# A change to a kernel

A Trainium2 kernel in raw Bass. Each change is traced through the code before it is run; then its result is given, and at the end why.

## The inputs

From the reference program:

~~~python
D_MODEL = 1024
BATCH = 1
SEQ = 256
DEPTH = 1
HEAD_DIM = 64
NSA_HEADS = D_MODEL // (2 * HEAD_DIM)
NSA_KV_GROUPS = max(1, NSA_HEADS // 4)
NSA_HPG = NSA_HEADS // NSA_KV_GROUPS
NSA_CMP_LEN = 32
NSA_CMP_STRIDE = 16
NSA_CMP_HID = 128
NSA_SEL_BLOCK = 64
NSA_SEL_TOP = 16
NSA_WINDOW = 512
NSA_Q_CHUNK = 64
MOBA_HEADS = D_MODEL // (2 * HEAD_DIM)
MOBA_BLOCK = 256
MOBA_TOP = 3
MOBA_Q_CHUNK = 32
N_EXPERTS = 32
TOP_K = 4
D_FF = 1024
SWIGLU_LIMIT = 7.0
SWIGLU_ALPHA = 1.702
MOE_BLOCK = 128
EPS = 1e-6
NEG = -1e30
FORCE_SCORE = 1e4
NSA_W = NSA_HEADS * HEAD_DIM
NSA_KV_W = NSA_KV_GROUPS * HEAD_DIM
MOBA_W = MOBA_HEADS * HEAD_DIM
MIX_W = NSA_W + MOBA_W
IN_WIDTHS = (NSA_W, NSA_KV_W, NSA_KV_W, NSA_KV_W, NSA_KV_W, NSA_KV_W, NSA_KV_W,
             3 * NSA_HEADS, MOBA_W, MOBA_W, MOBA_W)
IN_W = sum(IN_WIDTHS)
_gather_blocks = jax.vmap(jax.vmap(lambda blocks, idx: blocks[idx]))
DEPTH_2 = 2
N_META = 16
N_MIXERS = 2
SB_HEADS = 16
Q_BLOCK = 128
LRU_BLOCKS = 8
def setup_inputs(seed=0):
    out = dict(first_inputs(seed))
    for name, value in second_inputs(seed + 1).items():
        if name != "x":
            out[name + "_2"] = value
    return out
def setup_inputs(seed=0):
    import zlib
    import numpy as np
    out = dict(_drawn_inputs(seed))
    spreads = {}
    factors = {'ada_b': 2.932,
     'ln1_g': 8.0,
     'ln2_g': 4.435,
     'nsa_q_gain': 8.0,
     'nsa_k_gain': 8.0,
     'nsa_cmp_pos': 3.545,
     'moba_q_gain': 8.0,
     'moba_k_gain': 8.0,
     'router_b': 3.46,
     'exp_b1': 8.0,
     'exp_b2': 42.502,
     'norm_mix_2': 3.074,
     'lru_conv_b_2': 49.584,
     'lru_b_rg_2': 200.0,
     'lru_b_ig_2': 163.539,
     'norm_final_2': 23.533,
     'norm_mlp_2': 6.531}
    for name, (base, spread) in spreads.items():
        noise = np.random.default_rng([zlib.crc32(name.encode()), seed]).standard_normal(out[name].shape)
        drawn = base * np.exp(spread * noise) if base else spread * noise
        out[name] = jnp.asarray(drawn.astype(out[name].dtype))
    for name, factor in factors.items():
        out[name] = (out[name] * factor).astype(out[name].dtype)
    return out
~~~

## The kernel

This version passes the check below. Parts that the changes do not touch are left out, as marked.

~~~python
from contextlib import ExitStack
import numpy as np
import concourse.bass as bass
from concourse import mybir
F32 = mybir.dt.float32
BF16 = mybir.dt.bfloat16
I32 = mybir.dt.int32
ALU = mybir.AluOpType
ACT = mybir.ActivationFunctionType
AX = mybir.AxisListType
ds = bass.ds
P = 128
D = 1024
C = D // P
T = 256
META = 16
TT = META + T
DH = 64
EXPERTS = 32
# ... lines 20 to 22 left out
FF = 1024
# ... lines 24 to 28 left out
RING = 4
SLOT = 4096
ARENA = 32544
IN_CHUNKS = [(0, 512), (512, 512), (1024, 280), (1304, 512), (1816, 512), (2328, 512)]
IN_W = 2840
Z_KC, Z_VC, Z_KS, Z_VS, Z_KW, Z_VW, Z_G, Z_QM, Z_KM, Z_VM = 512, 640, 768, 896, 1024, 1152, 1280, 1304, 1816, 2328
HEAD_NORMS = {0: (0, 8, 0), 1: (Z_KS, 2, 8), 2: (Z_KW, 2, 10), 3: (Z_QM, 8, 12), 4: (Z_KM, 8, 20)}
HEAD_STATS = 28
A_LOADS = ([("ada", 0, k) for k in range(4)]
           + [("in", 0, c) for c in range(6)] + [("cmp", 0, 0)]
           + [("ada", group, k) for group in (1, 2) for k in range(4)] + [("wout", 0, h) for h in range(2)])
A_CMP, A_N = A_LOADS.index(("cmp", 0, 0)), len(A_LOADS)
MOD_BANK, MOD_TURN_BANK = (6, 7, 7), (5, 7, 7)
B_LOADS = ([("qkv", 0, c) for c in range(6)] + [("wo", 0, c) for c in range(2)]
           + [("up", 0, c) for c in range(8)] + [("down", 0, c) for c in range(8)]
           + [("lin", 0, c) for c in range(3)] + [("gates", 0, 0), ("lin", 0, 3)] + [("lout", 0, c) for c in range(2)]
           + [("up", 1, c) for c in range(8)] + [("down", 1, c) for c in range(8)])
# ... lines 46 to 52 stand in the diff
PC_CONVB, PC_BRG, PC_BIG, PC_LAM, PC_NMIX, PC_NMLP, PC_NFIN, PC_GAIN, PC_POS = 128, 136, 144, 152, 160, 176, 192, 200, 204
PARAM_ROWS = (104, 108)
PARAMS = ([("ada_b", 8, 48), ("ln1_g", 56, 8), ("ln2_g", 64, 8), ("lru_conv_w_2", 72, 32)],
          [("lru_conv_b_2", 0, 8), ("lru_b_rg_2", 8, 8), ("lru_b_ig_2", 16, 8), ("lru_lambda_2", 24, 8),
           ("norm_mix_2", 32, 16), ("norm_mlp_2", 48, 16), ("norm_final_2", 64, 8),
           ("nsa_cmp_pos", 76, 32)])
GAINS = ("nsa_q_gain", "nsa_k_gain", "moba_q_gain", "moba_k_gain")
M_SH1, M_SC1, M_G1, M_SH2, M_SC2, M_G2 = 0, 8, 16, 24, 32, 40
N_QKV, N_WO, N_UP0, N_DOWN0, N_LIN, N_GIN, N_GATE, N_LOUT, N_UP1, N_DOWN1 = 0, 24, 32, 64, 72, 80, 81, 104, 112, 144
N_GIN1 = N_GATE + 16
UNITS = 12
TOKEN_BANKS = (6, 7, 2, 3)
SCORES = 768
def slot_amounts(loads, first, amount):
    amount, out = list(amount), []
    for n, (kind, *_) in enumerate(loads):
        r = (first + n) % RING
# ... lines 70 to 72 left out
A_AT, A_AMOUNT = slot_amounts(A_LOADS, 0, [0] * RING)
B_AT, _ = slot_amounts(B_LOADS, A_N, [n + 16 * EXPERTS for n in A_AMOUNT])
# ... lines 75 to 78 left out
def pass_freed(p, part):
    return ("w1_parts", p * 4 + (part + 1)) if part < 4 else ("w2_parts", p * 2 + (part - 3))
# ... lines 81 to 99 left out
    def link(self, ins):
        ins.then_inc(self.sem, 1)
        self.n += 1
        self.eng.wait_ge(self.sem, self.base + self.n)
class Area:
    def __init__(self, arena, at=0):
        self.arena, self.at = arena, at
    def take(self, *shape, dt=F32):
        size = int(np.prod(shape))
        words = size if dt in (F32, I32) else (size + 1) // 2
        part = self.arena[:, self.at:self.at + words]
        self.at += words
        assert self.at <= ARENA, self.at
        if dt != F32:
            part = part.bitcast(dt)
        names = "abcd"[:len(shape)]
        if len(shape) > 1:
            part = part.rearrange(f"p ({' '.join(names)}) -> p {' '.join(names)}",
                                  **{n: s for n, s in zip(names[1:], shape[1:])})
        return part
class Memory:
    def __init__(self, nc, ctx):
        def sb(name, shape, dt=F32):
            return ctx.enter_context(nc.sbuf_tensor(name, shape, dt))
        self.ring = sb("ring", [P, RING, SLOT])
# ... lines 125 to 127 left out
        self.rstd = sb("rstd", [P, TT])
# ... lines 129 to 139 left out
        self.lasts = sb("lasts", [1, EXPERTS], I32)
        self.ps = ctx.enter_context(nc.psum_tensor("ps", [P, 8, 512], F32))
        arena = sb("arena", [P, ARENA])
        a = Area(arena)
        self.x_tok = a.take(2, D)
        self.meta_tok = a.take(D)
# ... lines 146 to 166 left out
        self.zsq = a.take(2, 512)
        self.ss = a.take(2, HEAD_STATS)
        self.hroot = a.take(2, HEAD_STATS)
        self.hrstd = a.take(2, HEAD_STATS)
        self.gates = a.take(2, 24)
        self.twice = a.take(2, 4, P)
        self.hid = a.take(P)
        self.hid2 = a.take(P)
        self.hidT = a.take(P)
        self.cw2 = a.take(2, DH)
        self.kcn = a.take(2, DH)
        self.kcz = a.take(2, 16)
        self.cstat = a.take(8)
        self.cs = a.take(16, 16)
        self.ce = a.take(16, 16)
        self.cmx = a.take(4, 16)
        self.fac = a.take(3, 8)
# ... lines 184 to 189 stand in the diff
        self.sh_logit = a.take(EXPERTS)
        self.part = a.take(T)
        self.sh_row = a.take(512)
        self.diag = self.zsq.rearrange("p t (a d) -> p (t a) d", a=4)
        self.rw_sh = self.twice.rearrange("p t g d -> p (t g d)")[:, 0:C * EXPERTS].rearrange("p (c e) -> p c e", c=C)
        self.blk = Area(arena).take(2, 16, CAP)
        a = Area(arena)
        self.scores = a.take(2, SCORES)
        self.probs12 = a.take(2, SCORES)
        assert a.at <= early_end
        def spare(tile):
            return tile[:].rearrange("p c t -> p (c t)")
        self.g, self.lin, self.sg, self.act = (spare(self.sq)[:, 512 * n:512 * n + 512] for n in range(4))
        self.sel = spare(self.sq)[:, 2048:2176].rearrange("p (t n) -> p t n", t=2)
        self.actq, self.y = (spare(self.hn)[:, 512 * n:512 * n + 512] for n in range(2))
        self.aT = spare(self.hn)[:, 1024:1536].rearrange("p (q n) -> p q n", q=4)
        self.selz = spare(self.hn)[:, 1536:2048].rearrange("p (t n) -> p t n", t=2)
        self.wT = self.root[:, 16:272].rearrange("p (t n) -> p t n", t=2)
        a = Area(arena)
# ... lines 209 to 217 stand in the diff
        self.marked = a.take(2, 36)
        self.top8 = a.take(2, 8)
        self.repl = a.take(2, 8)
        self.pick = a.take(2, EXPERTS)
        self.ew = a.take(2, EXPERTS)
        self.nbig = a.take(2)
        self.gsum = a.take(2)
        self.upper = a.take(P)
        self.key = a.take(2, CHUNKS * EXPERTS)
        self.wt = a.take(2, CHUNKS * EXPERTS)
        self.plan = a.take(6, EXPERTS)
        self.column = a.take(2)
        self.rowno = a.take(1)
        self.slots = a.take(P)
        self.selw = a.take(2, P)
# ... lines 233 to 243 stand in the diff
        self.bv = a.take(C, TT)
        self.vtok = a.take(3, D)
        self.bO = a.take(C, TT)
        self.za = a.take(3, 2, 432)
        self.sp = a.take(2, 2, 432)
        self.w = a.take(2, 2, 432)
        self.lower = a.take(P)
        self.mones = a.take(P)
        self.bmask = a.take(432, dt=BF16)
        self.identb = a.take(P, dt=BF16)
        a = Area(arena)
        self.mlp = a.take(32, TT)
        self.relu = a.take(8, TT)
        a = Area(arena)
        self.gx = a.take(C, TT)
        self.g3 = a.take(C, TT)
        self.rec = a.take(C, TT + 4)
# ... lines 261 to 268 left out
        self.out_tok = Area(arena).take(2, D)
# ... lines 270 to 272 left out
c_loaded x_loaded p0_loaded p1_loaded router_loaded bias_loaded
# ... lines 274 to 276 left out
z_done z_copied doubled heads_ssq heads_root heads_normed gates_ready
turned turned_act turned_dve
cmp_hidden cmp_tanh_in cmp_tanh cmp_gelu cmp_hidT_done cmp_hidT cmp_kv_done cmp_kroot_in cmp_kroot
cmp_k_ready cmp_kT_done cmp_kT cmp_scored cmp_exp_in cmp_exp cmp_probs
scored  maxed exped factored scaled flipped flipped_dve flipped_act o_parts o_copied
diag_ready sh_in_ready sh_made sh_read
wout_done x1_ready x1_squared x1_summed parts_done part_ready
logits_done top_ready gate_exp picked weights_ready ranks_done w_turned w_placed h2_turned h2_placed
pool_moe routed split_ready
sel_ready gathered he_ready he_turned hTe_ready selt_done selz_ready selw_ready planned plan_turned w1_parts u_read g_ready sg_ready
a_ready a_turned aT_ready w2_parts y_ready scattered added
acc_turned x2_ready
b_root b_rstd b_squared b_summed_up b_h_ready b_relu
chunk_done down_parts chunk_dve v_turned v_placed b_consts
b_scored b_clamped b_exp b_ln b_sp b_summed b_w b_o_done b_o_copied
mlp_ready
gate_squared gate_tanh_in gate_tanh u_ready r_ready lam_in lam_out a_in a_exp mult_in mult_root lru_y
final_turned out_ready_dve out_ready_act out_stored
""".split()
class Signals:
# ... lines 297 to 303 stand in the diff
def program_sync(nc, sp, m, s, a):
    def slot(n):
        return m.ring[:, n, :]
    def source(kind, layer, c):
        if kind == "ada":
            src = a["ada_w"][0, 2 * P * c:2 * P * (c + 1), 2048 * layer:2048 * (layer + 1)]
            return [(slice(0, P), 4096, 2048, src.rearrange("(k p) n -> p k n", p=P))]
        if kind == "in":
            c0, w = IN_CHUNKS[c]
            return [(slice(0, P), 8 * w, w, a["w_in"][0, :, c0:c0 + w].rearrange("(k p) n -> p k n", p=P))]
        if kind == "cmp":
            return [(slice(0, P), 4096, P, a["nsa_cmp_w1"][0].rearrange("v (k p) n -> p (v k) n", p=P))]
        if kind == "wout":
            src = a["w_out"][0].rearrange("(b h i d) n -> b h d i n", b=2, h=2, i=4)
            return [(slice(64 * h, 64 * h + 64), 2048, 512, src[b, h, :, :, 512 * c:512 * c + 512])
                    for h in range(2) for b in range(2)]
        if kind == "gates":
            return [(slice(0, P), 1024, P, a[name][0].rearrange("n i j -> i n j"))
                    for name in ("lru_w_rg_2", "lru_w_ig_2")]
        if kind == "down":
            half, group = c // 4, c % 4
            src = a["mlp_w_down_2"][layer, D * group:D * (group + 1), 512 * half:512 * half + 512]
        else:
# ... lines 327 to 330 left out
            src = a[name][layer, :, 512 * c:512 * c + 512]
        return [(slice(0, P), 4096, 512, src.rearrange("(k p) n -> p k n", p=P))]
    def load(n, load_of, sem):
        for q, (rows, words, width, src) in enumerate(source(*load_of)):
            at = words * (q % 2)
            dst = m.ring[rows, n, at:at + words].rearrange("p (k n) -> p k n", n=width)
            sp.dma_start(dst, src).then_inc(sem, 16)
    def wait_for(signal):
        name, value = signal
        sp.wait_ge(s[name], value)
    def rows_of(name):
        src = a[name]
        while len(src.shape) > 1:
            names = "abcd"[:len(src.shape)]
            src = src.rearrange(f"{' '.join(names)} -> ({' '.join(names)})")
        return src.rearrange("(r p) -> r p", p=P)
    def small_parameters(n):
        for name, row, rows in PARAMS[n]:
            sp.dma_start(m.params[row:row + rows, n, :], rows_of(name)).then_inc(s[f"p{n}_loaded"], 16)
    sp.dma_start(m.params[0:C, 0, :], rows_of("c")).then_inc(s["c_loaded"], 16)
    sp.dma_start(m.x_tok, a["x"][0].rearrange("(t p) d -> p t d", p=P)).then_inc(s["x_loaded"], 16)
    for n, load_of in enumerate(A_LOADS):
# ... lines 353 to 358 stand in the diff
            small_parameters(1)
            for g, name in enumerate(GAINS):
                for h in range(2):
                    row = PC_GAIN - P + g
                    sp.dma_start(m.params[row:row + 1, 1, DH * h:DH * h + DH], a[name]).then_inc(s["p1_loaded"], 16)
            sp.dma_start(m.meta_tok[0:META, :], a["meta_tokens_2"]).then_inc(s["p1_loaded"], 16)
            sp.dma_start(m.rw[:], a["router_w"][0].rearrange("(k p) e -> p k e", p=P)).then_inc(s["router_loaded"], 16)
# ... lines 366 to 373 stand in the diff
            src = a["exp_w1"][0, ds(expert, 1), 2 * P * part:2 * P * (part + 1), :]
            sp.dma_start(m.ring[:, r, :], src.rearrange("e (p k) n -> p (e k n)", p=P)).then_inc(s.loaded[r], 16)
        else:
            src = a["exp_w2"][0, ds(expert, 1), 512 * (part - 4):512 * (part - 3), :]
            sp.dma_start(m.w2[:, part - 4, :],
                         src.rearrange("e (p k) n -> p (e k n)", p=P)).then_inc(s.w2_loaded[part - 4], 16)
    for part in range(PASS_LOADS):
        if part == 2:
            sp.wait_ge(s["o_copied"], 8)
            for j in range(len(HELD)):
                load_held(j)
# ... lines 385 to 390 stand in the diff
    passes = sp.value_load(m.passes[0:1, 0:1], min_val=EXPERTS, max_val=MAX_PASSES)
    def load_expert(expert, from_part=0):
        last = sp.value_load(m.lasts[0:1, ds(expert - 1, 1)], min_val=0, max_val=MAX_PASSES - 1)
        for part in range(from_part, PASS_LOADS):
# ... lines 395 to 406 stand in the diff
            wait_for(b_freed(n - RING))
        load(B_AT[n][0], load_of, s.loaded[B_AT[n][0]])
def program_gpsimd(nc, pool, m, s, a):
    g = nc.gpsimd
    chain = Chain(pool, s["pool_chain"])
    link = chain.link
    link(g.memset(m.ident[:], 0.0))
    link(g.affine_select(out=m.ident[:], in_=m.ident[:], pattern=[[-1, P]], compare_op=ALU.not_equal,
                         fill=1.0, base=0, channel_multiplier=1))
    link(g.memset(m.ones[:], 1.0))
    link(g.memset(m.eps[:], EPS))
    g.memset(m.kcz, 0.0).then_inc(s["ident_ready"], 1)
    g.memset(m.vcz, 0.0).then_inc(s["consts_ready"], 1)
    link(g.iota(m.dist[:, 0:P], pattern=[[-1, P]], base=0, channel_multiplier=1,
                allow_small_or_imprecise_dtypes=True))
    link(g.iota(m.dist[:, P:384], pattern=[[-1, 2 * P]], base=P, channel_multiplier=1,
                allow_small_or_imprecise_dtypes=True))
    link(g.affine_select(out=m.dist[:, 0:P], in_=m.dist[:, 0:P], pattern=[[-1, P]], compare_op=ALU.is_ge,
                         fill=FAR, base=0, channel_multiplier=1))
    link(g.affine_select(out=m.dist[:, P:384], in_=m.dist[:, P:384], pattern=[[-1, 2 * P]],
                         compare_op=ALU.is_ge, fill=FAR, base=P, channel_multiplier=1))
    link(g.iota(m.cdist, pattern=[[P, 2], [-16, 16]], base=-15, channel_multiplier=1,
                allow_small_or_imprecise_dtypes=True))
    link(g.tensor_scalar(m.cdist, m.cdist, -0.5, None, ALU.add))
    link(g.affine_select(out=m.cdist, in_=m.cdist, pattern=[[P, 2], [-16, 16]], compare_op=ALU.is_ge,
                         fill=FAR, base=-31, channel_multiplier=1))
    link(g.memset(m.cmask, 1.0))
    link(g.affine_select(out=m.cmask, in_=m.cmask, pattern=[[P, 2], [0, 8], [-16, 16]],
                         compare_op=ALU.is_ge, fill=0.0, base=-31, channel_multiplier=1))
    for i in range(4):
        for h in range(2):
            sl = slope(i + 4 * h)
            cb = m.cbias.rearrange("p (t i) h n -> p t i h n", t=2)[:, :, i, h, :]
            link(g.tensor_scalar(cb, m.cdist, -sl, None, ALU.mult))
            link(g.tensor_scalar(m.bias[:, i, 384 * h:384 * h + 256], m.dist[:, P:384], -sl, None, ALU.mult))
            link(g.tensor_scalar(m.bias[:, i, 384 * h + 256:384 * h + 384], m.dist[:, 0:P], -sl, None, ALU.mult))
    g.memset(m.cpz, 0.0).then_inc(s["consts_ready"], 1)
    pool.wait_ge(s["x_turned"], 5)
    g.memset(m.blk, 0.0).then_inc(s["doubled"], 1)
    pool.wait_ge(s["z_copied"], 4)
# ... lines 447 to 452 stand in the diff
            pool.wait_ge(s["mod_ready"], 2)
            g.tensor_tensor(m.diag, m.ident[:].unsqueeze(1).to_broadcast([P, C, P]),
                            m.modT[:, M_SH2:M_SH2 + C].unsqueeze(2).to_broadcast([P, C, P]),
                            ALU.mult).then_inc(s["diag_ready"], 1)
        pool.wait_ge(s["factored"], u + 1)
        pr = probs_of(m, u)
        fac = m.fac[:, u % 3, :]
        for at, n, f in ((0, 256, 0), (256, P, 2)):
            v = pr.rearrange("p (h k) -> p h k", h=2)[:, :, at:at + n]
            g.tensor_tensor(v, v, fac[:, f:f + 2].unsqueeze(2).to_broadcast([P, 2, n]),
                            ALU.mult).then_inc(s["scaled"], 1)
    pool.wait_ge(s["o_copied"], 8)
    g.memset(m.padded[:, :, EXPERTS:36], -3e38).then_inc(s["pool_moe"], 1)
    g.memset(m.repl, -3e38).then_inc(s["pool_moe"], 1)
    link(g.memset(m.upper, 1.0))
    link(g.affine_select(out=m.upper, in_=m.upper, pattern=[[1, P]], compare_op=ALU.is_gt, fill=0.0,
                         base=0, channel_multiplier=-1))
    link(g.iota(m.slots.rearrange("p (d n) -> p d n", d=2), pattern=[[0, 2], [1, CAP]], base=1,
                channel_multiplier=0, allow_small_or_imprecise_dtypes=True))
    link(g.iota(m.index, pattern=[[1, EXPERTS]], base=0, channel_multiplier=0,
                allow_small_or_imprecise_dtypes=True))
    link(g.iota(m.rowno, pattern=[[0, 1]], base=0, channel_multiplier=1,
                allow_small_or_imprecise_dtypes=True))
    link(g.memset(m.eye3, 1.0))
    link(g.memset(m.eye3[96:P, :], 0.0))
    for q in range(3):
        part = m.eye3[32 * q:32 * q + 32, :]
        link(g.affine_select(out=part, in_=part, pattern=[[-1, EXPERTS]], compare_op=ALU.is_equal,
# ... lines 481 to 515 stand in the diff
    link(g.memset(m.lower, -1.0))
    link(g.affine_select(out=m.lower, in_=m.lower, pattern=[[-1, P]], compare_op=ALU.is_ge, fill=0.0,
                         base=0, channel_multiplier=1))
    link(g.memset(m.mones, -1.0))
    link(g.memset(m.identb, 0.0))
    link(g.affine_select(out=m.identb, in_=m.identb, pattern=[[-1, P]], compare_op=ALU.not_equal,
                         fill=1.0, base=0, channel_multiplier=1))
    link(g.memset(m.bmask, 0.0))
    for at, n in ((0, TT), (TT, TT - P), (2 * TT - P, META)):
        part = m.bmask[:, at:at + n]
        link(g.affine_select(out=part, in_=part, pattern=[[1, n]], compare_op=ALU.is_gt, fill=NEG,
                             base=0, channel_multiplier=-1))
    link(g.memset(m.vtok[:, 2, :], 0.0))
    g.memset(m.za[:, 0, 0, 0:1], 0.0).then_inc(s["b_consts"], 1)
    def sum_squares(number, chunks):
        lo = first_token(number)
        for c in range(1, chunks):
# ... lines 533 to 545 left out
def program_tensor(nc, pe, m, s, a):
# ... lines 547 to 549 left out
    def a_slot(n):
        r, amount = A_AT[n]
        pe.wait_ge(s.loaded[r], amount)
        return m.ring[:, r, :]
    def b_slot(n):
        r, amount = B_AT[n]
        pe.wait_ge(s.loaded[r], amount)
        return m.ring[:, r, :].rearrange("p (k n) -> p k n", n=512)
    pe.wait_ge(s["ident_ready"], 1)
    def turn_params(out, n, rows):
        turn(out[:, 0:rows], m.params[0:rows, n, :], ident[0:rows, 0:rows]).then_inc(s["prm_turned"], 1)
# ... lines 561 to 575 left out
    def modulation_half(group, half):
        k, kk = half // 2, half % 2
        if group == 2 and half == 0:
            pe.wait_ge(s["mod_ready"], 2)
        w = a_slot(A_LOADS.index(("ada", group, k))).rearrange("p (k n) -> p k n", n=2048)
        for r in range(4):
            last = mm(bank(MOD_BANK[group])[32 * r:32 * r + 32, :], m.condR[:, half, :],
                      w[:, kk, 512 * r:512 * r + 512], start=(half == 0), stop=(half == 7))
# ... lines 584 to 591 left out
    for half in range(2):
        modulation_half(0, half)
# ... lines 594 to 596 left out
    for half in range(2, 8):
        modulation_half(0, half)
# ... lines 599 to 643 left out
    for n, at in enumerate((Z_KS, Z_KW)):
# ... lines 645 to 647 left out
    pe.wait_ge(s["doubled"], 3)
# ... lines 649 to 675 left out
        last = mm(bank(2)[0:64, 64 * v:64 * v + 64], m.hidT[:, 64 * v:64 * v + 64], m.cw2[:, v, :],
                  start=True, stop=True)
# ... lines 678 to 691 left out
    def score(u):
        q, i, _ = unit_of(u)
        b = 2 * (u % 2)
        keys, rows = keys_of(u), (slice(0, 64), slice(64, 128))
        for at, n, q0 in ((0, 256, P), (256, P, 0)):
            for h in range(2):
                last = mm(bank(b + h)[:, at:at + n], m.qT[rows[h], q, i, q0:q0 + P], keys[rows[h], 0:n],
# ... lines 699 to 711 left out
    def weigh(u):
# ... lines 713 to 715 left out
        rows = (slice(0, 64), slice(64, 128))
# ... lines 717 to 720 left out
        if branch == 0:
            for h in range(2):
                mm(out[rows[h], 0:T], m.vcz[:, h, :], pt[:, :, 3 * P:4 * P], start=True, stop=False)
        for h in range(2):
            mm(out[rows[h], 0:T], m.z[:, 0, vals[h]:vals[h] + DH], pt[:, h, 0:T],
               start=(branch is None), stop=False)
        for h in range(2):
            last = mm(out[rows[h], P:T], m.z[:, 1, vals[h]:vals[h] + DH], pt[:, h, T:T + P],
# ... lines 729 to 743 left out
    for u in range(UNITS + 3):
# ... lines 745 to 772 left out
        if u >= 3:
# ... lines 774 to 776 left out
            if o >= 1 and branch in (0, None):
                pe.wait_ge(s["o_copied"], o)
# ... lines 779 to 786 left out
    pe.wait_ge(s["o_copied"], 8)
# ... lines 788 to 803 left out
    def idle_products(count):
        for _ in range(count):
# ... lines 806 to 819 left out
        last = logit_parts(c)
# ... lines 821 to 826 left out
        last = mm(bank(3)[:, EXPERTS * t:EXPERTS * t + EXPERTS], m.part[:, P * t:P * t + P], m.eye4, start=True,
                  stop=True)
# ... lines 829 to 831 left out
    pe.wait_ge(s["pool_moe"], 3)
# ... lines 833 to 841 left out
    def turn_plan():
# ... lines 843 to 846 left out
        for t in range(2):
            last = turn(bank(4)[:, P * t:P * t + P], m.wtile[:, t, :], ident)
        last.then_inc(s["w_turned"], 1)
    def base():
        pe.wait_ge(s["w_placed"], 1)
        pe.wait_ge(s["bias_loaded"], 64)
        for n in range(4):
# ... lines 854 to 856 left out
            mm(bank(TOKEN_BANKS[n]), m.wT[:, t, :], m.b2[:, 512 * h:512 * h + 512], start=True,
# ... lines 858 to 868 left out
    def scatter(p, read):
        pe.wait_ge(s["y_ready"], p)
        pe.wait_ge(s["selz_ready"], p)
        for n in range(4):
            t, h = n // 2, n % 2
            rows = slice(64 * h, 64 * h + 64)
            if n == 2:
                pe.wait_ge(s["u_read"], read)
            mm(bank(TOKEN_BANKS[n]), m.selz[rows, h, P * t:P * t + P], m.y[rows, :], start=True,
# ... lines 878 to 883 left out
    pe.wait_ge(s["split_ready"], 1)
    def expert_pass(p, expert, first=False):
# ... lines 886 to 888 left out
        for part in range(2):
            for h in range(2):
                mm(bank(2 + part)[64 * h:64 * h + 64, :], m.hot,
                   m.b1parts[:, part, 512 * h:512 * h + 512], start=True, stop=False)
        for kk in range(4):
            r = (A_N + kk) % RING
            pe.wait_ge(s.loaded[r], expert * 16 + (A_AMOUNT[r] + 16))
            w = m.ring[:, r, :].rearrange("p (k n) -> p k n", n=2 * FF)
            for k in (2 * kk, 2 * kk + 1):
                lhs = m.hTe[:, k % 4, 64 * (k // 4):64 * (k // 4) + 64]
                for part in range(2):
                    for h in range(2):
                        at = FF * part + 512 * h
# ... lines 902 to 925 left out
        for half in range(2):
            pe.wait_ge(s.w2_loaded[half], expert * 16 + 16)
            w = m.w2[:, half, :].rearrange("p (k n) -> p k n", n=D)
            for q in range(4):
                for h in range(2):
                    last = mm(bank(5)[64 * h:64 * h + 64, :], m.aT[:, q, 64 * half:64 * half + 64],
                              w[:, q, 512 * h:512 * h + 512], start=(half == 0 and q == 0),
                              stop=(half == 1 and q == 3))
            last.then_inc(s["w2_parts"], 1)
    expert_pass(0, 0, first=True)
    passes = pe.value_load(m.passes[0:1, 0:1], min_val=EXPERTS, max_val=MAX_PASSES)
    with pe.Fori(1, passes) as p:
        expert_pass(p, pe.value_load(m.table[0:1, 1, ds(p, 1)], min_val=0, max_val=EXPERTS - 1))
# ... lines 939 to 974 left out
    for n in range(6):
        t, h = n // 2, n % 2
        rows = min(P, TT - P * t)
        for q in range(4):
            last = turn(bank(n)[0:rows, P * q:P * q + P], m.bv[:, 4 * h + q, P * t:P * t + rows], ident)
        last.then_inc(s["v_turned"], 1)
    pe.wait_ge(s["v_placed"], 6)
    def b_score(i):
        outs = [bank(2 * (i % 3) + h) for h in range(2)]
        rows = (slice(0, 64), slice(64, P))
        for h in range(2):
            mm(outs[h][:, 0:432], m.identb, m.bmask, start=True, stop=False, skip_group_check=True)
        for k0, keys, at in ((0, P, 0), (P, P, TT), (2 * P, META, 416)):
            for h in range(2):
                last = mm(outs[h][0:keys, at:at + TT - k0], m.bk[rows[h], i, k0:k0 + keys], m.bq[rows[h], i, k0:TT],
                          start=False, stop=False, skip_group_check=True)
        last.then_inc(s["b_scored"], 1)
    def b_accumulate(i):
        for h in range(2):
            out, sp = bank(2 * (i % 3) + h), m.sp[:, i % 2, h, :]
            mm(out[:, 0:432], m.lower, sp, start=False, stop=False, skip_group_check=True)
            mm(out[:, P:TT], m.mones, sp[:, TT:416], start=False, stop=False, skip_group_check=True)
            late = out[:, P:416].rearrange("p (b n) -> p b n", b=2)[:, :, P:TT - P]
            last = mm(late, m.mones, sp[:, 416:432].unsqueeze(1).to_broadcast([P, 2, META]), start=False, stop=True,
                      skip_group_check=True)
        last.then_inc(s["b_summed"], 1)
    def b_weigh(i):
        out = bank(6 + i % 2)
        for part, (q0, at) in enumerate(((0, 0), (P, TT), (2 * P, 416))):
# ... lines 1004 to 1024 left out
    def mlp(layer, n_up, n_down, l_up, l_down, norm_number, relu_before):
# ... lines 1026 to 1030 left out
        for half in range(2):
            for group in range(4):
                w = b_slot(l_down + 4 * half + group)
                for q in range(4):
                    for k in range(C):
                        f = C * group + k
                        if half == 0 and q == 0:
                            pe.wait_ge(s["mlp_ready"], 32 * layer + f + 1)
                        last = mm(bank(4 * half + q)[:, lo:TT], w[:, k, P * q:P * q + P], m.mlp[:, f, lo:TT],
# ... lines 1040 to 1044 left out
                if layer == 1 and half == 1 and group == 1:
# ... lines 1046 to 1070 left out
    gates = m.ring[:, r, 0:2048].rearrange("p (g n j) -> p g n j", g=2, n=8)
# ... lines 1072 to 1102 left out
        last = mm(bank(4 + t)[:, 0:1], m.sq[:, C - 1, META + P * t:META + P * t + P], m.ones[:, 0:1], start=False,
                  stop=True)
    last.then_inc(s["norm_summed"], 1)
GELU_A, GELU_B = 0.044715, 0.7978845608028654
def program_scalar(nc, act, m, s, a):
    f = nc.scalar.activation
    bank = m.bank
    def copy(dst, src, name, scale=1.0):
        f(dst, src, ACT.Copy, scale=scale).then_inc(s[name], 1)
# ... lines 1112 to 1121 left out
    f(m.root[:, 0:T], bank(7)[:, 0:T], ACT.Sqrt, bias=m.eps[:], scale=1.0 / D).then_inc(s["root_ready"], 1)
    for v in range(12):
# ... lines 1124 to 1126 left out
        dst, src = m.z[:, t, c0:c0 + w], bank(v % 4)[:, 0:w]
        if c in (0, 3, 4):
            dst = dst.rearrange("p (i h d) -> p i h d", h=2, i=4)
            src = src.rearrange("p (h i d) -> p i h d", h=2, i=4)
        copy(dst, src, "z_copied")
        if t == 1 and c in HEAD_NORMS:
            _, heads, s0 = HEAD_NORMS[c]
# ... lines 1134 to 1159 left out
    for u in range(UNITS + 4):
        if u >= 4:
            q, i, branch = unit_of(u - 4)
            if branch != 0:
                o = i if q == 0 else 4 + i
                act.wait_ge(s["o_parts"], u - 3)
                copy(m.OT[:, o, :], bank(6)[:, 0:T], "o_copied")
        if u < UNITS:
            act.wait_ge(s["maxed"], u + 1)
            if u >= 3:
                act.wait_ge(s["flipped"], 2 * (u - 2))
            sc, pr = m.scores[:, u % 2, :], probs_of(m, u)
            for q, (at, n) in enumerate(((0, 256), (384, 256), (256, P), (640, P))):
                last = f(pr[:, at:at + n], sc[:, at:at + n], ACT.Exp, bias=m.nmax[:, u % 3, q:q + 1], scale=-1.0,
                         accum_out=m.sums[:, u % 3, q:q + 1])
            last.then_inc(s["exped"], 1)
        if 2 <= u < UNITS + 2:
            n = u - 2
            width = 512 if unit_of(n)[2] == 0 else 384
            act.wait_ge(s["flipped"], 2 * n + 2)
# ... lines 1180 to 1190 stand in the diff
        for t in range(2):
            h2 = m.h2[:, t, 512 * half:512 * half + 512]
            copy(h2.rearrange("p (a k d) -> p a d k", a=2, k=2),
                 bank(4 + 2 * t + half).rearrange("p (a d k) -> p a d k", a=2, k=2), "h2_placed")
    for c in range(C):
        act.wait_ge(s["x1_ready"], c + 1)
        f(m.sq[:, c, META:TT], m.xT[:, c, META:TT], ACT.Square).then_inc(s["x1_squared"], 1)
        if c == 5:
            place_tokens(0)
    act.wait_ge(s["norm_summed"], 2)
    f(m.root[:, 0:2], m.ps[:, 1:3, 0], ACT.Sqrt, bias=m.eps[:], scale=1.0 / D).then_inc(s["root_ready"], 1)
    place_tokens(1)
    act.wait_ge(s["top_ready"], 1)
    for t in range(2):
        f(m.ew[:, t, :], m.padded[:, t, 0:EXPERTS], ACT.Exp, bias=m.nbig[:, t:t + 1]).then_inc(s["gate_exp"], 1)
    nc.scalar.preload_act_table(ACT.Sigmoid)
    def expert_pass(p):
# ... lines 1208 to 1218 left out
    passes = act.value_load(m.passes[0:1, 0:1], min_val=EXPERTS, max_val=MAX_PASSES)
    with act.Fori(1, passes) as p:
# ... lines 1221 to 1226 left out
    def root(number):
        lo = first_token(number)
        act.wait_ge(s["norm_summed"], 3 + number)
        f(m.root[:, lo:TT], bank(7)[:, lo:TT], ACT.Sqrt, bias=m.eps[:], scale=1.0 / D).then_inc(s["b_root"], 1)
# ... lines 1231 to 1271 left out
    for h in range(2):
        half = slice(4 * h, 4 * h + 4)
        act.wait_ge(s["a_in"], 4 * h + 4)
        f(m.am[:, half, :], m.la[:, half, :], ACT.Exp).then_inc(s["a_exp"], 1)
        act.wait_ge(s["a_exp"], 3 * h + 1)
        f(m.r[:, half, :], m.am[:, half, :], ACT.Square).then_inc(s["a_exp"], 1)
        f(m.th[:, half, :], m.la[:, half, :], ACT.Tanh).then_inc(s["a_exp"], 1)
    for h in range(2):
        half = slice(4 * h, 4 * h + 4)
        act.wait_ge(s["mult_in"], h + 1)
        f(m.th[:, half, :], m.th[:, half, :], ACT.Sqrt, scale=-1.0).then_inc(s["mult_root"], 1)
# ... lines 1283 to 1289 left out
    gate_square(slice(0, 4), 4)
    gate_square(4, 5)
    gate_tanh(slice(0, 4), 1)
# ... lines 1293 to 1304 left out
    f(m.root[:, 0:2], m.ps[:, 4:6, 0], ACT.Sqrt, bias=m.eps[:], scale=1.0 / D).then_inc(s["b_root"], 1)
    act.wait_ge(s["b_rstd"], 5)
    for t in range(2):
        act.wait_ge(s["final_turned"], C)
        copy(m.out_tok[:, t, 512:D], bank(2 * t + 1), "out_ready_act", scale=m.rstd[:, t:t + 1])
def program_vector(nc, dve, m, s, a):
# ... lines 1311 to 1313 left out
    link = chain.link
    def col(at, n=1):
# ... lines 1316 to 1329 left out
    def modulation(group):
        dve.wait_ge(s["mod_turned"], group + 1)
        src = bank(MOD_TURN_BANK[group]).rearrange("p (q r x) -> p r q x", q=4, r=4)[:, :, :, 0]
        dst = m.modT[:, 16 * group:16 * group + 16].rearrange("p (r q) -> p r q", r=4)
        bias = col(PC_ADAB + 16 * group, 16).rearrange("p (r q) -> p r q", r=4)
        v.tensor_tensor(dst, src, bias, ALU.add).then_inc(s["mod_ready"], 1)
# ... lines 1336 to 1338 left out
    link(v.reciprocal(m.rstd[:, 0:T], m.root[:, 0:T]))
    link(v.tensor_tensor(m.hn[:, :, META:TT], m.xT[:, :, META:TT], m.rstd[:, 0:T].unsqueeze(1).to_broadcast([P, C, T]),
# ... lines 1341 to 1355 left out
    for c, (at, heads, s0) in HEAD_NORMS.items():
# ... lines 1357 to 1373 left out
    def blocks(kv, b, n):
        dve.wait_ge(s["turned"], n + 1)
        dve.wait_ge(s["doubled"], 1)
        for g in range(2):
            for l in range(2):
                rows = slice(64 * l, 64 * l + 64)
                src = bank(b)[rows, 256 * g:256 * g + 256].rearrange("p (n k l) -> p k n l", k=8, l=2)
                for k0 in range(2):
                    pos = m.prm[rows, PC_POS + 16 * kv + 8 * k0:PC_POS + 16 * kv + 8 * k0 + 8]
                    last = v.tensor_tensor(m.blk[rows, kv, 8 * k0:8 * k0 + 8, 32 * g:32 * g + 15],
                                           src[:, :, k0:k0 + 15, l],
# ... lines 1385 to 1412 left out
    for h in range(2):
        rows = slice(64 * h, 64 * h + 64)
        last = v.tensor_scalar(m.kcz[rows, h, 0:15], bank(2)[rows, 256 + 32 * h:256 + 32 * h + 15],
                               m.prm[rows, PC_GAIN + 1:PC_GAIN + 2], None, ALU.mult)
# ... lines 1417 to 1421 left out
    v.tensor_tensor(m.cs, m.cs, m.cmx[:, 0, :].unsqueeze(2).to_broadcast([P, 16, 16]),
                    ALU.subtract).then_inc(s["cmp_exp_in"], 1)
# ... lines 1424 to 1435 left out
    for u in range(UNITS + 2):
# ... lines 1437 to 1452 left out
        if u < UNITS:
            _, i, _ = unit_of(u)
# ... lines 1455 to 1459 left out
            for q, (h, at, n) in enumerate(((0, 0, 256), (1, 0, 256), (0, 256, P), (1, 256, P))):
                cols = slice(384 * h + at, 384 * h + at + n)
# ... lines 1462 to 1507 left out
    link(v.reciprocal(m.rstd[:, 0:2], m.root[:, 0:2]))
    dve.wait_ge(s["pool_moe"], 3)
    dve.wait_ge(s["logits_done"], 1)
    for t in range(2):
        last = v.scalar_tensor_tensor(m.padded[:, t, 0:EXPERTS], bank(3)[:, EXPERTS * t:EXPERTS * t + EXPERTS],
                                      m.rstd[:, t:t + 1], m.sh_logit, ALU.mult, ALU.add)
    link(last)
    for t in range(2):
        last = v.max(m.top8[:, t, :], m.padded[:, t, 0:EXPERTS])
# ... lines 1517 to 1519 left out
        last = v.match_replace(m.marked[:, t, :], m.repl[:, t, :], m.padded[:, t, :], 3e38)
# ... lines 1521 to 1528 left out
    def select(code):
        for t in range(2):
            v.tensor_scalar(m.sel[:, t, :], m.slots[:, 0:CAP], m.key[:, t, ds(code, 1)], m.rstd[:, t:t + 1],
# ... lines 1532 to 1546 left out
    def begin():
# ... lines 1548 to 1560 left out
    v.tensor_scalar(m.lasts[:], upto[0:1, :], -1.0, None, ALU.add).then_inc(s["routed"], 1)
# ... lines 1562 to 1564 left out
    link(v.tensor_tensor(first, upto, needed, ALU.subtract))
# ... lines 1566 to 1574 left out
        last = v.tensor_scalar(m.key[:, :, EXPERTS * c:EXPERTS * (c + 1)], m.key[:, :, 0:EXPERTS], -float(CAP * c),
                               None, ALU.add)
# ... lines 1577 to 1581 left out
    for t in range(2):
        last = v.tensor_scalar(m.wtile[:, t, 0:EXPERTS], m.ew[:, t, :], m.gsum[:, t:t + 1], None, ALU.mult)
    last.then_inc(s["weights_ready"], 1)
    dve.wait_ge(s["weights_ready"], 1)
    link(v.tensor_copy(m.wt.rearrange("p t (c e) -> p t c e", c=CHUNKS),
                       m.wtile[:, :, 0:EXPERTS].unsqueeze(2).to_broadcast([P, 2, CHUNKS, EXPERTS])))
# ... lines 1588 to 1593 left out
    def code_of(p):
        return dve.value_load(m.table[0:1, 0, ds(p, 1)], min_val=0, max_val=CHUNKS * EXPERTS - 1)
    def expert_pass(p, first=False):
# ... lines 1597 to 1614 left out
        if first:
            begin()
# ... lines 1617 to 1621 left out
    passes = dve.value_load(m.passes[0:1, 0:1], min_val=EXPERTS, max_val=MAX_PASSES)
    with dve.Fori(1, passes) as p:
# ... lines 1624 to 1630 left out
    def token_scale(number):
        dve.wait_ge(s["b_root"], number + 1)
        lo = first_token(number)
        v.reciprocal(m.rstd[:, lo:TT], m.root[:, lo:TT]).then_inc(s["b_rstd"], 1)
# ... lines 1635 to 1643 left out
    for n in range(24):
        dve.wait_ge(s["chunk_done"], n + 1)
        src = bank(n % 8)[:, 0:TT]
        if n < 8:
            last = v.scalar_tensor_tensor(m.bq[:, n, :], src, DH ** -0.5, m.rstd[:], ALU.mult, ALU.mult)
        elif n < 16:
            last = v.tensor_tensor(m.bk[:, n - 8, :], src, m.rstd[:], ALU.mult)
        else:
            last = v.tensor_tensor(m.bv[:, n - 16, :], src, m.rstd[:], ALU.mult)
        last.then_inc(s["chunk_dve"], 1)
    for n in range(6):
        t, h = n // 2, n % 2
        rows = min(P, TT - P * t)
        dve.wait_ge(s["v_turned"], n + 1)
        v.tensor_copy(m.vtok[0:rows, t, 512 * h:512 * h + 512], bank(n)[0:rows, :]).then_inc(s["v_placed"], 1)
# ... lines 1659 to 1667 left out
    def softplus(i):
# ... lines 1669 to 1672 left out
        v.tensor_tensor(m.sp[:, i % 2], m.ps[:, q:q + 2, 0:432], m.za[:, i % 3], ALU.max).then_inc(s["b_sp"], 1)
# ... lines 1674 to 1685 left out
    def mlp(layer, number, n_up, n_down, done, gain):
        lo = first_token(number)
        token_scale(number)
        for n in range(32):
# ... lines 1690 to 1692 left out
            v.scalar_tensor_tensor(m.relu[:, n % 8, lo:TT], bank(n % 8)[:, lo:TT], 0.0, m.rstd[:, lo:TT], ALU.max,
# ... lines 1694 to 1704 left out
    def gate_input(n):
        dve.wait_ge(s["chunk_done"], (N_GIN if n == 0 else N_GIN1 - 1 + n) + 1)
        v.tensor_tensor(m.gx[:, n, META:TT], bank(n)[:, META:TT], m.rstd[:, META:TT], ALU.mult).then_inc(
            s["chunk_dve"], 1)
    for c in range(C):
        dve.wait_ge(s["chunk_done"], N_LIN + c + 1)
        v.tensor_tensor(m.rec[:, c, 3:3 + TT], bank(c)[:, 0:TT], m.rstd[:], ALU.mult).then_inc(s["chunk_dve"], 1)
# ... lines 1712 to 1724 left out
    first, second = slice(0, 4), slice(4, 8)
    def entered(h, half):
        dve.wait_ge(s["r_ready"], 12 + 4 * h)
        link(v.tensor_tensor(m.ig[:, half, :], m.ig[:, half, :], m.u[:, half, :], ALU.mult))
    def complement(h, half):
        dve.wait_ge(s["a_exp"], 3 * h + 3)
        v.scalar_tensor_tensor(m.th[:, half, :], m.r[:, half, :], 1.0, m.th[:, half, :], ALU.add,
                               ALU.mult).then_inc(s["mult_in"], 1)
    def weighted(h, half):
        dve.wait_ge(s["mult_root"], h + 1)
        link(v.tensor_tensor(m.ig[:, half, :], m.ig[:, half, :], m.th[:, half, :], ALU.mult))
# ... lines 1736 to 1782 left out
    v.reciprocal(m.rstd[:, 0:2], m.root[:, 0:2]).then_inc(s["b_rstd"], 1)
    dve.wait_ge(s["b_rstd"], 5)
    dve.wait_ge(s["final_turned"], C)
    for t in range(2):
        v.tensor_scalar(m.out_tok[:, t, 0:512], bank(2 * t), m.rstd[:, t:t + 1], None,
                        ALU.mult).then_inc(s["out_ready_dve"], 1)
INPUTS = ["x", "c", "ada_w", "ada_b", "ln1_g", "ln2_g", "w_in", "nsa_q_gain", "nsa_k_gain", "nsa_cmp_pos",
          "nsa_cmp_w1", "nsa_cmp_w2", "moba_q_gain", "moba_k_gain", "w_out", "router_w", "router_b",
          "exp_w1", "exp_b1", "exp_w2", "exp_b2", "meta_tokens_2", "norm_mix_2", "norm_mlp_2",
# ... lines 1792 to 1794 left out
def build(nc, a, out):
    with ExitStack() as ctx:
        m = Memory(nc, ctx)
        s = Signals(nc, ctx)
        block = ctx.enter_context(nc.Block())
        @block.sync
        def _(sp):
            program_sync(nc, sp, m, s, a)
            for t in range(2):
                sp.wait_ge(s["out_ready_dve"], t + 1)
                sp.dma_start(out[0, P * t:P * t + P, 0:512], m.out_tok[:, t, 0:512]).then_inc(s["out_stored"], 16)
                sp.wait_ge(s["out_ready_act"], t + 1)
                sp.dma_start(out[0, P * t:P * t + P, 512:D], m.out_tok[:, t, 512:D]).then_inc(s["out_stored"], 16)
            sp.wait_ge(s["out_stored"], 64)
        @block.gpsimd
        def _(pool):
            program_gpsimd(nc, pool, m, s, a)
        @block.scalar
        def _(act):
            program_scalar(nc, act, m, s, a)
        @block.vector
        def _(dve):
            program_vector(nc, dve, m, s, a)
        @block.tensor
        def _(pe):
            program_tensor(nc, pe, m, s, a)
def kernel(**inputs):
# ... lines 1822 to 1830 left out
    out = nc.dram_tensor("out", (1, T, D), F32, kind="ExternalOutput").ap()
# ... lines 1832 to 1834 left out
~~~

## The check

Each version is built for the chip and then run in the instruction-level simulator with its race detector on. The run must end, and the outputs must be finite and agree with the reference within bounds. A version can fail by a data race, a semaphore race, a deadlock, NaN or inf, wrong values, a read of memory that it has not written, or a refusal by the build. The simulator fills memory that was never written with NaN and refuses most reads of bytes that still belong to an earlier tile.

## Change 1, to the kernel above

~~~diff
--- before.py
+++ after.py
@@ -46,7 +46,7 @@
 B_QKV, B_WO, B_UP0, B_DOWN0, B_LIN, B_GATES, B_LIN3, B_LOUT, B_UP1, B_DOWN1 = 0, 6, 8, 16, 24, 27, 28, 29, 31, 39
 DMAS_OF = {"wout": 4, "gates": 2}
 PASS_LOADS = 6
-HELD = (20, 24, 28)
+HELD = ((18, 4096), (22, 4096), (26, 4096), (30, 2048))
 PIECE = 512
 MAX_PASSES = EXPERTS + T * TOP_K // CAP - 1
 PC_C, PC_ADAB, PC_LN1, PC_LN2, PC_CONVW = 0, 8, 56, 64, 72
@@ -184,6 +184,7 @@
         self.sums = a.take(3, 4)
         self.nmax = a.take(3, 4)
         self.OT = a.take(C, T)
+        early_all = a.at
         a = Area(arena, ARENA - 864)
         self.eye4 = a.take(EXPERTS)
         self.sh_in = a.take(EXPERTS)
@@ -209,9 +210,6 @@
         self.h2 = a.take(2, D)
         self.acc = a.take(2, D)
         self.wtile = a.take(2, P)
-        self.b2 = a.take(D)
-        self.b1 = a.take(2, FF)
-        self.b1parts = a.take(2, FF, dt=BF16)
         self.he = a.take(512)
         self.hTe = a.take(4, P)
         self.padded = a.take(2, 36)
@@ -233,11 +231,19 @@
         self.eye3 = a.take(EXPERTS, dt=BF16)
         self.hot = a.take(CAP, dt=BF16)
         self.index = a.take(EXPERTS)
-        w2_at = ARENA - 864 - 2 * SLOT
-        held_at = w2_at - len(HELD) * SLOT
+        self.seen = a.take(1)
+        bias_at = ARENA - 864 - 2 * D
+        w2_at = bias_at - 2 * SLOT
+        held_at = w2_at - sum(words for _, words in HELD)
         assert a.at <= held_at
-        self.held = Area(arena, held_at).take(len(HELD), SLOT)
-        self.w2 = Area(arena, w2_at).take(2, SLOT)
+        a = Area(arena, held_at)
+        self.held = [a.take(words) for _, words in HELD]
+        self.w2 = a.take(2, SLOT)
+        assert early_all <= bias_at - 2 * FF
+        self.b1 = Area(arena, bias_at - 2 * FF).take(2, FF)
+        a = Area(arena, bias_at)
+        self.b2 = a.take(D)
+        self.b1parts = a.take(2, FF, dt=BF16)
         a = Area(arena)
         self.bq = a.take(C, TT)
         self.bk = a.take(C, TT)
@@ -297,7 +303,8 @@
     def __init__(self, nc, ctx):
         self.sem = {name: ctx.enter_context(nc.semaphore(name)) for name in SEMAPHORES}
         self.loaded = [ctx.enter_context(nc.semaphore(f"loaded{s}")) for s in range(RING)]
-        self.held_loaded = [ctx.enter_context(nc.semaphore(f"held_loaded{j}")) for j in range(len(HELD))]
+        self.held_loaded = ctx.enter_context(nc.semaphore("held_loaded"))
+        self.rest_loaded = ctx.enter_context(nc.semaphore("rest_loaded"))
         self.w2_loaded = [ctx.enter_context(nc.semaphore(f"w2_loaded{s}")) for s in range(2)]
     def __getitem__(self, name):
         return self.sem[name]
@@ -353,6 +360,11 @@
         if n >= RING:
             wait_for(a_freed(n - RING))
         load(A_AT[n][0], load_of, s.loaded[A_AT[n][0]])
+        if load_of == ("in", 0, 5):
+            for q in range(3):
+                sp.dma_start(m.b1[32 * q:32 * q + 32, :, :],
+                             a["exp_b1"][0].rearrange("e (g n) -> e g n", g=2)).then_inc(s["bias_loaded"], 16)
+            sp.dma_start(m.b2[0:EXPERTS, :], a["exp_b2"][0]).then_inc(s["bias_loaded"], 16)
         if n == 0:
             small_parameters(0)
         elif n == RING - 1:
@@ -366,8 +378,16 @@
             sp.dma_start(m.rb[:], a["router_b"]).then_inc(s["router_loaded"], 16)
             sp.dma_start(m.cw2, a["nsa_cmp_w2"][0].rearrange("v p d -> p v d")).then_inc(s["router_loaded"], 16)
     def load_held(j):
-        src = a["exp_w1"][0, HELD[j], 0:2 * P, :]
-        sp.dma_start(m.held[:, j, :], src.rearrange("(p k) n -> p (k n)", p=P)).then_inc(s.held_loaded[j], 16)
+        expert, words = HELD[j]
+        src = a["exp_w1"][0, expert, 0:2 * P, :].rearrange("(p k) n -> p (k n)", p=P)
+        sp.dma_start(m.held[j], src[:, 0:words]).then_inc(s.held_loaded, 16)
+    def load_rest(j):
+        expert, words = HELD[j]
+        r = A_N % RING
+        last = sp.value_load(m.lasts[0:1, expert - 1:expert], min_val=0, max_val=MAX_PASSES - 1)
+        wait_for(pass_freed(last, 0))
+        src = a["exp_w1"][0, expert, 0:2 * P, :].rearrange("(p k) n -> p (k n)", p=P)
+        sp.dma_start(m.ring[:, r, words:SLOT], src[:, words:SLOT]).then_inc(s.rest_loaded, 16)
     def load_part(part, expert):
         if part < 4:
             r = (A_N + part) % RING
@@ -385,6 +405,7 @@
         if part < 4:
             wait_for(a_freed(A_N + part - RING))
         elif part == 4:
+            sp.wait_ge(s["split_ready"], 1)
             sp.wait_ge(s["wout_done"], C)
         load_part(part, 0)
     sp.wait_ge(s["routed"], 1)
@@ -395,12 +416,15 @@
             wait_for(pass_freed(last, part))
             load_part(part, expert)
     begin = 1
-    for held in HELD + (EXPERTS,):
+    for j, (held, words) in enumerate(HELD):
         with sp.Fori(begin, held) as expert:
             load_expert(expert)
-        if held < EXPERTS:
-            load_expert(held, from_part=1)
+        if words < SLOT:
+            load_rest(j)
+        load_expert(held, from_part=1)
         begin = held + 1
+    with sp.Fori(begin, EXPERTS) as expert:
+        load_expert(expert)
     sp.wait_ge(s["w1_parts"], passes * 4)
     for n, load_of in enumerate(B_LOADS):
         if n >= RING:
@@ -447,6 +471,24 @@
     for t in range(2):
         src = m.z[:, t, Z_KC:Z_KS].rearrange("p (g d) -> p g d", g=4).unsqueeze(2).to_broadcast([P, 4, 2, DH])
         g.tensor_copy(m.twice[:, t].rearrange("p g (c d) -> p g c d", c=2), src).then_inc(s["doubled"], 1)
+    pool.wait_ge(s["doubled"], 3)
+    link(g.memset(m.b2[EXPERTS:64, :], 0.0))
+    link(g.memset(m.b2[64:P, :], 0.0))
+    link(g.memset(m.b1parts[96:P, :, :], 0.0))
+    pool.wait_ge(s["bias_loaded"], 64)
+    for half in range(2):
+        link(g.tensor_copy(m.b1parts[0:96, half, :], m.b1[0:96, half, :]))
+    for q in (1, 2):
+        for r in range(q, 3):
+            rows = slice(32 * r, 32 * r + 32)
+            for half in range(2):
+                link(g.tensor_tensor(m.b1[rows, half, :], m.b1[rows, half, :], m.b1parts[rows, half, :], ALU.subtract))
+                last = g.tensor_copy(m.b1parts[rows, half, :], m.b1[rows, half, :])
+                if (q, r, half) == (2, 2, 1):
+                    last.then_inc(s["split_ready"], 1)
+                else:
+                    link(last)
+    pool.wait_ge(s["split_ready"], 1)
     for u in range(UNITS):
         if u == 8:
             pool.wait_ge(s["heads_normed"], 5)
@@ -481,35 +523,24 @@
                              fill=0.0, base=0, channel_multiplier=1))
     link(g.memset(m.key, -1.0))
     link(g.memset(m.wt, 0.0))
-    link(g.memset(m.wtile, 0.0))
-    link(g.memset(m.b2[EXPERTS:64, :], 0.0))
-    link(g.memset(m.b2[64:P, :], 0.0))
-    g.memset(m.b1parts[96:P, :, :], 0.0).then_inc(s["pool_moe"], 1)
+    link(g.memset(m.seen, 0.0))
+    g.memset(m.wtile, 0.0).then_inc(s["pool_moe"], 1)
     pool.wait_ge(s["pool_moe"], 3)
-    pool.wait_ge(s["bias_loaded"], 64)
-    link(g.tensor_copy(m.b1parts[0:96, :, :], m.b1[0:96, :, :]))
-    for q in (1, 2):
-        for r in range(q, 3):
-            rows = slice(32 * r, 32 * r + 32)
-            link(g.tensor_tensor(m.b1[rows], m.b1[rows], m.b1parts[rows], ALU.subtract))
-            last = g.tensor_copy(m.b1parts[rows], m.b1[rows])
-            if (q, r) == (2, 2):
-                last.then_inc(s["split_ready"], 1)
-            else:
-                link(last)
     pool.wait_ge(s["split_ready"], 1)
     pool.wait_ge(s["routed"], 1)
     r = A_N % RING
-    for j, expert in enumerate(HELD):
+    for j, (expert, words) in enumerate(HELD):
         last = pool.value_load(m.lasts[0:1, expert - 1:expert], min_val=0, max_val=MAX_PASSES - 1)
         name, value = pass_freed(last, 0)
         pool.wait_ge(s[name], value)
-        seen = m.b1[0:32, 0, 0:1]
+        seen = m.seen[0:32, :]
         link(g.tensor_tensor(seen, seen, seen, ALU.subtract))
-        pool.wait_ge(s.held_loaded[j], 16)
-        for at in range(0, SLOT, PIECE):
-            put = g.tensor_copy(m.ring[:, r, at:at + PIECE], m.held[:, j, at:at + PIECE])
-            if at + PIECE < SLOT:
+        pool.wait_ge(s.held_loaded, 16 * len(HELD))
+        if words < SLOT:
+            pool.wait_ge(s.rest_loaded, 16)
+        for at in range(0, words, PIECE):
+            put = g.tensor_copy(m.ring[:, r, at:at + PIECE], m.held[j][:, at:at + PIECE])
+            if at + PIECE < words:
                 link(put)
         put.then_inc(s.loaded[r], 16)
     pool.wait_ge(s["x2_ready"], C)
@@ -1180,11 +1211,6 @@
             if n >= 2:
                 act.wait_ge(s["o_parts"], n - 1)
             copy(m.PT[:, n % 2, 1, 0:width], bank(5)[:, 0:width], "flipped_act")
-    act.wait_ge(s["o_copied"], 8)
-    for q in range(3):
-        act.dma_start(m.b1[32 * q:32 * q + 32, :, :],
-                      a["exp_b1"][0].rearrange("e (g n) -> e g n", g=2)).then_inc(s["bias_loaded"], 16)
-    act.dma_start(m.b2[0:EXPERTS, :], a["exp_b2"][0]).then_inc(s["bias_loaded"], 16)
     nc.scalar.preload_act_table(ACT.Sqrt)
     def place_tokens(half):
         act.wait_ge(s["h2_turned"], half + 1)
~~~

### Trace

1. Hunks in order.
 - `HELD` becomes four (expert, words) pairs: 18, 22, 26 with 4096 words and 30 with 2048.
 - `early_all` records the end of the early layout.
 - `b2`, `b1`, `b1parts` leave the expert layout, and `seen` joins it.
 - `held`, `w2`, `b1`, `b2`, `b1parts` get new places.
 - One `held_loaded` replaces a list, and `rest_loaded` is new.
 - The bias DMAs move from the scalar queue to the sync queue, after load ("in",0,5).
 - `load_held` takes part of a row, and `load_rest` is new.
 - Part 4 also waits for `split_ready`.
 - The expert load loop is rewritten.
 - The bias split moves ahead of the attention loop on GpSimd. The third `pool_moe` increment moves to `wtile`. The held copy uses `seen` and the new semaphores.
 - The scalar engine loses four DMAs and a wait on `o_copied`.

2. Does the expert layout still fit? `bias_at` = 32544 - 864 - 2048 = 29632, `w2_at` = 29632 - 8192 = 21440, and the held total is 14336, so `held_at` = 7104.
With CAP 64 and CHUNKS 4 (their definitions are left out, but `[:, h, 64*...]` slices and MAX_PASSES fit them), the layout adds: h2 2048, acc 4096, wtile 4352, he 4864, hTe 5376, padded and marked 5520, top8 and repl 5552, pick and ew 5680, nbig and gsum 5684, upper 5812, key and wt 6324, plan 6516, column and rowno 6519, slots 6647, selw 6903, eye3 6919, hot 6951, index 6983, seen 6984 words.
That is 120 words (480 bytes) under 7104. The arena size itself is unchanged.

3. Where do the biases lie? `b1` takes [27584, 29632), inside `w2[:,1]` at [25536, 29632). `b2` takes [29632, 30656) and `b1parts`, 2048 bf16 in 1024 words, ends at 31680, exactly where the tail area with `eye4` starts.
`assert early_all <= bias_at - 2*FF` requires the early layout to end by 27584. Its lines 146 to 166 are left out, so the total cannot be formed. The visible sizes (zsq through OT come to 5616 words, x_tok and meta_tok to 3072) do not contradict it.

4. Can a bias DMA land on live early data? If the assert holds, no early buffer reaches 27584, and `scores`, `probs12` and `blk` lie at the bottom. Nothing printed uses [27584, 31680) before the DMAs, so early issue is safe.

5. Can the `w2` load overwrite `b1` while it is still read? Part 4 does `sp.wait_ge(s["split_ready"], 1)` before `load_part(4, 0)`, and part 5 is issued later on the same sequencer, so it stands behind the same wait.
On GpSimd every split instruction is linked through `pool_chain`, and the last one, (2, 2, 1), carries the `split_ready` increment. That instruction is the last reader of `b1`. The bias DMAs have finished by then, since GpSimd waited for 64. The overlap is ordered.

6. Is the split arithmetic preserved? The first copies cover rows 0:96 for both halves. Then q=1 treats row groups 1 and 2, and q=2 treats group 2, each half subtracting and then copying. Halves are disjoint columns, so per-half order gives the old values.
Row starts 32 and 64 are as before, operands are SBUF, and GpSimd touches no PSUM. Rows 96:P of `b1parts` and rows 32:P of `b2` are zeroed first. The `b2` DMA writes only rows 0:32, so it cannot collide with those memsets.

7. Who orders `b2`'s zeros before `base()`? PE there waits `w_placed` and `bias_loaded` 64. Earlier it waits `pool_moe` 3. Increments are now padded, repl and wtile, still three, and the third is issued after all linked memsets. So `b2`'s zeros precede it, and `seen`, `key` and `wt` do as well.
`b1parts` is covered by `pe.wait_ge(s["split_ready"], 1)` before the first pass.

8. Could the moved GpSimd block deadlock? It waits `doubled` 3: one increment comes from blk and two from the `twice` copies, all earlier on GpSimd. It then waits `bias_loaded` 64, from four sync DMAs of 16 each.
Those follow load index 9, whose gate is `a_freed(5)`, an input-projection chunk. That does not need the attention probabilities that GpSimd scales afterwards. No cycle appears. The sum 64 is the full total, which avoids the partial-completion warning of the Trainium skill's DMA page: four DMAs share the semaphore, but only the final total is waited.

9. Held DMAs now cover [7104, 21440) after `o_copied` 8; before, they covered [11200, 23488). Is OT, read by the output product after `o_copied`, hit? Previously OT had to avoid [11200, 23488), and its 2048 words come last in a layout whose preceding group alone spans 3568 words. The upper placement is consistent with a layout of about 25000 words. `w2`, now starting at 21440, waits `wout_done`.
The newly held [7104, 11200) was before written after the same `o_copied` 8 in most places (`b1` to 7424, `b1parts`, then padded onward from 9472). Words 8448 to 9472 were he and hTe, written later. The early owner there is left out; score operands and `z` are finished when the eighth output is copied. No printed line shows a later reader.

10. The smaller tables shift down too: he, hTe at [4352, 5376) and padded to seen at [5376, 6984). Those words were old `b2` and `b1`, DMA-written after the same `o_copied` 8. GpSimd writes them after its own wait on 8.

11. Run the load loop. j=0: Fori(1,18), then expert 18 from part 1, begin 19. j=1: 19 to 21, then 22. j=2: 23 to 25, then 26. j=3: 27 to 29, `load_rest(3)`, expert 30 from part 1, begin 31. The closing Fori(31,32) loads expert 31. Every expert from 1 to 31 is present once.

12. Is `load_rest` ordered? It loads `lasts[29]`, waits `w1_parts >= 4*last + 1`, so ring slot r is free from expert 29, and writes words 2048:4096. GpSimd waits the same signal and writes 0:2048 in four pieces of 512. The two are disjoint.
GpSimd waits `rest_loaded` 16 before its first piece, so the final `put` increment of `loaded[r]` covers the DMA as well. PE waits that increment. Columns match: `(k n)` with n = 2048, so held is k=0 and the rest is k=1.

13. Is `loaded[r]` raced by GpSimd and sync? Expert 31's part 0 waits the freeing by expert 30's last pass, which follows PE's wait on GpSimd's increment. Expert 29's load was consumed before GpSimd's increment. Each sum of 16 per expert is unambiguous. `held_loaded` is waited at 64, the total of four DMAs, never an intermediate value.

14. `seen` is zeroed under a link before `seen - seen`, has shape [32,1], and lies clear of held. Its next owner is the later layout, after `x2_ready`.

15. The scalar wait on `o_copied` 8 is gone. Next are a table preload, then `place_tokens`, whose `h2` writes wait `h2_turned` from PE, after `pe.wait_ge(s["o_copied"], 8)`. Its Squares wait `x1_ready`, downstream of the same point. No order is lost.

16. No fault follows from the printed lines. The riskiest new access is the `w2[:,1]` DMA over `b1`, closed by `sp.wait_ge(s["split_ready"], 1)`. Residual doubt rests on the unseen early layout: its assert, and words 8448 to 9472. The forecast is a pass.

Verdict before the run: it passes the check (chance of passing: 86 in 100).

### Result

The version passed the check. It also gave the right result on a Trainium2 chip.

## Why change 1 passed

A near version read memory that it had not written, or went out of bounds:

~~~text
RuntimeError: Attempt to read data for sbuf tensor rstd (id: 10) accessed memory that's uninitialized
~~~

From that version to this one:

~~~diff
--- before.py
+++ after.py
@@ -232,4 +232,5 @@
         self.hot = a.take(CAP, dt=BF16)
         self.index = a.take(EXPERTS)
+        self.seen = a.take(1)
         bias_at = ARENA - 864 - 2 * D
         w2_at = bias_at - 2 * SLOT
@@ -523,4 +524,5 @@
     link(g.memset(m.key, -1.0))
     link(g.memset(m.wt, 0.0))
+    link(g.memset(m.seen, 0.0))
     g.memset(m.wtile, 0.0).then_inc(s["pool_moe"], 1)
     pool.wait_ge(s["pool_moe"], 3)
@@ -532,5 +534,5 @@
         name, value = pass_freed(last, 0)
         pool.wait_ge(s[name], value)
-        seen = m.rstd[0:32, TT - 1:TT]
+        seen = m.seen[0:32, :]
         link(g.tensor_tensor(seen, seen, seen, ALU.subtract))
         pool.wait_ge(s.held_loaded, 16 * len(HELD))
~~~

The easily broken place is the small operand that GpSimd subtracts from itself before each held copy. Under the old code it was `m.b1[0:32, 0, 0:1]`. `b1` now lies at [27584, 29632), inside `w2[:,1]`, so a new operand was needed.

The near version chose `m.rstd[0:32, TT - 1:TT]`, which is column 271. The writes of `rstd` printed before that point cover `m.rstd[:, 0:T]` (columns 0 to 255) and `m.rstd[:, 0:2]`. The printed writes that run to `TT`, as in `token_scale`, belong to the second block. The message names `rstd` and uninitialized memory but no instruction. The lines that differ take away only this use of `rstd`, and the check then passes with every other use in place, so the subtraction is the read.

Here `seen` has its own word, and `link(g.memset(m.seen, 0.0))` writes it and waits on the chain before the subtraction is issued on the same engine. The rule that a read needs an earlier write comes from the check and the message.

The other reuse, part 5 of `w2` over `b1`, is held by `sp.wait_ge(s["split_ready"], 1)`, since the copy that carries `split_ready` is the last reader of `b1`. Both bounds on the layout are asserted, and the build passed them.

The trace in hindsight. The forecast was right. Step 14 decided the place where the near version failed: `seen` is zeroed under a link before use. Step 5 closed the other main reuse.

One step is false. Step 10 says of he, hTe and padded to seen "GpSimd writes them after its own wait on 8". GpSimd writes only some: `v.max(m.top8` and the `m.marked` write are on the vector engine, and `f(m.ew` is on the scalar engine.

Step 2 assumed CAP 64 and CHUNKS 4; its sums to 6984 and 7104 recount. Step 9 guessed at "about 25000 words" and left the early owner of 8448 to 9472 open, and step 15 guessed at what precedes `x1_ready`; those lines are left out. The build settles both asserts. The run showed no conflict in the words step 9 left open.

To carry over. When a buffer that also served as a dummy operand is moved, check that the exact column of its replacement has been written before the first read. A tensor written only in columns 0 to 255 does not supply column 271.
